# A change to a kernel

A Trainium2 kernel in raw Bass. Each change is traced through the code before it is run; then its result is given, and at the end why.

## The inputs

From the reference program:

~~~python
D_MODEL = 1024
BATCH = 1
SEQ = 512
DEPTH = 2
CHUNK = 64
N_MEM = 256
SB_HEADS = 8
SB_HEAD_DIM = 64
SB_WIDTH = SB_HEADS * SB_HEAD_DIM
SB_BLOCK = 128
CV_WIDTH = D_MODEL // 2
CV_KERNEL = 31
SC_WIDTH = D_MODEL // 2
SC_KERNEL = 3
N_BRANCH = 3
OFF_SB = 0
OFF_CV = OFF_SB + 3 * SB_WIDTH
OFF_SC = OFF_CV + 2 * CV_WIDTH
OFF_GATE = OFF_SC + 3 * SC_WIDTH
IN_WIDTH = OFF_GATE + N_BRANCH * D_MODEL
XA_HEADS = 4
XA_HEAD_DIM = D_MODEL // XA_HEADS
PEER_HEADS = 8
N_KEYS = 128
N_EXPERTS = N_KEYS * N_KEYS
PEER_KEY_DIM = 128
PEER_TOPK = 16
PEER_BLOCK = 128
kernel_name = "hybrid_sb_conformer_shortconv_peer_block"
_drawn_inputs = setup_inputs
def setup_inputs(seed: int = 0) -> dict:
    key = jax.random.key(seed)
    ks = jax.random.split(key, 24)
    f32 = jnp.float32
    nrm = lambda k, shape, s: jax.random.normal(k, shape, f32) * s
    gain = lambda k, shape: 1.0 + 0.01 * jax.random.normal(k, shape, f32)
    L, D = DEPTH, D_MODEL
    return {
        "x": jax.random.normal(ks[0], (BATCH, SEQ, D), f32),
        "mem": jax.random.normal(ks[1], (BATCH, N_MEM, D), f32),
        "norm_mix_g": gain(ks[2], (L, D)),
        "w_in": nrm(ks[3], (L, D, IN_WIDTH), D ** -0.5),
        "conv_dw_w": nrm(ks[4], (L, CV_KERNEL, CV_WIDTH), CV_KERNEL ** -0.5),
        "conv_dw_b": nrm(ks[5], (L, CV_WIDTH), 0.01),
        "conv_ln_g": gain(ks[6], (L, CV_WIDTH)),
        "conv_ln_b": nrm(ks[7], (L, CV_WIDTH), 0.01),
        "sc_w": nrm(ks[8], (L, SC_KERNEL, SC_WIDTH), SC_KERNEL ** -0.5),
        "w_branch": nrm(ks[9], (L, N_BRANCH, SB_WIDTH, D), SB_WIDTH ** -0.5),
        "b_gate": nrm(ks[10], (L, N_BRANCH * D), 0.01),
        "w_out": nrm(ks[11], (L, D, D), D ** -0.5),
        "norm_xa_g": gain(ks[12], (L, D)),
        "norm_mem_g": gain(ks[13], (L, D)),
        "xa_wq": nrm(ks[14], (L, D, D), D ** -0.5),
        "xa_wkv": nrm(ks[15], (L, D, 2 * D), D ** -0.5),
        "xa_wo": nrm(ks[16], (L, D, D), D ** -0.5),
        "norm_ffn_g": gain(ks[17], (L, D)),
        "peer_wq": nrm(ks[18], (L, D, PEER_HEADS * 2 * PEER_KEY_DIM), D ** -0.5),
        "peer_keys": nrm(ks[19], (L, PEER_HEADS, 2, N_KEYS, PEER_KEY_DIM), PEER_KEY_DIM ** -0.5),
        "peer_u": nrm(ks[20], (L, N_EXPERTS, D), D ** -0.5),
        "peer_v": nrm(ks[21], (L, N_EXPERTS, D), PEER_HEADS ** -0.5),
        "final_g": gain(ks[22], (D,)),
    }
def setup_inputs(seed=0):
    import zlib
    import numpy as np
    out = dict(_drawn_inputs(seed))
    spreads = {}
    factors = {'conv_ln_g': 3.082,
     'conv_ln_b': 3.306,
     'b_gate': 3.616,
     'norm_xa_g': 5.547,
     'norm_mem_g': 4.755,
     'final_g': 31.926,
     'norm_ffn_g': 3.615}
    for name, (base, spread) in spreads.items():
        noise = np.random.default_rng([zlib.crc32(name.encode()), seed]).standard_normal(out[name].shape)
        drawn = base * np.exp(spread * noise) if base else spread * noise
        out[name] = __import__('jax').numpy.asarray(drawn.astype(out[name].dtype))
    for name, factor in factors.items():
        out[name] = (out[name] * factor).astype(out[name].dtype)
    return out
~~~

## The kernel

This version passes the check below. Parts that the changes do not touch are left out, as marked.

~~~python
from contextlib import ExitStack
import concourse.bass as bass
from concourse import mybir
P = 128
T = 512
D = 1024
KC = D // P
LAYERS = 2
TB = T // P
N_MEM = 256
MB = N_MEM // P
SB_TILES = 4
# ... lines 13 to 17 left out
PH = 8
LISTS = 2 * PH
NK = 128
TOPK = 16
SEL = PH * TOPK
NEG = -3.0e38
# ... lines 24 to 29 left out
GT = P
DT = T - GT
DB = DT // P
FRONT = 12 + 8 + 12
BACK = 8 + 16 + 8 + 8 + 16
GATES = 3 * KC
PAIRS = NK // 2
FIRST = FRONT // 4 + KC + BACK // 4
GROUPS = P // 16
HALVES = 2 * GROUPS
LEAD = 10
# ... lines 41 to 47 stand in the diff
SELS = (SEL - SEL_EARLY) // (PAIRS // STEPS)
assert SEL_EARLY % GB == 0 and SELS % GB == 0
USES = FIRST + 4 * PAIRS // 4
G1 = FRONT // 4 + KC
ROUNDED = [KC - 1 + 8 + USES - FIRST] * 3 + [8 + USES - FIRST]
STREAM = 4 * PAIRS
HROWS = 16
ROUNDS = 2 * KC
F32 = mybir.dt.float32
F32R = mybir.dt.float32r
BF16 = mybir.dt.bfloat16
# ... lines 59 to 61 left out
AX = mybir.AxisListType
ZW = [T - P * sb for sb in range(TB)]
ZO = [0, 512, 1024, 896]
ZCOLS = sum(ZW)
CONSTS = ("ident", "ones", "negones", "tri", "iota", "negmask", "iota16")
def build_trunk(nc, xT, memT, par_d, const_d, front_d, gates_d, branch_d, back_d, keys_d, expert_d, up_rows, down_rows, outT):
    gate_d = nc.dram_tensor("gate_table", (DB * GROUPS, P, NK, 16), F32, kind="Internal").ap()
    early_d = nc.dram_tensor("early_gelu", (2 * EARLY, P, DT), F32, kind="Internal").ap()
    ctx = ExitStack()
    with ctx:
        def sem(name):
            return ctx.enter_context(nc.semaphore(name))
        top = [(nc.sbuf_base + 63) // 64 * 64]
        def region(size):
            at = top[0]
            top[0] += (size + 31) // 32 * 32
            return at
        def place(name, at, shape, dt):
            return nc.alloc_sbuf_tensor_at(name, [P] + list(shape), dt, offset=at)
# ... lines 81 to 84 left out
        WHI, WLO = region(RING * 4), region(RING * 4)
        whi = place("whi", WHI, [RING], F32R)
        wlo = place("wlo", WLO, [RING], F32R)
        TAIL = 4 * 1024 * 4
        early = (place("early0", RAW + TAIL, [DT], F32), place("early1", WHI + TAIL, [DT], F32))
        selT = place("selT", WLO + TAIL, [3, P], F32)
        h = place("h", region(KC * T * 4), [KC, T], F32)
        XHI, XLO = region(KC * T * 4), region(KC * T * 4)
        xhi = place("xhi", XHI, [KC, T], F32R)
        xlo = place("xlo", XLO, [KC, T], F32R)
        xtok = place("xtok", XHI, [KC, T], F32)[:, :, 0:GT]
        acc = place("acc", XLO, [KC, T], F32)[:, :, 0:GT]
        E = region(24 * T * 4)
        bhi = place("bhi", E, [12, T], F32R)
        blo = place("blo", E + 12 * T * 4, [12, T], F32R)
        sp = place("sp", E + 4 * T * 4, [ZCOLS], F32)
        soft = place("soft", E + 16 * T * 4, [ZCOLS], F32)
        mhi = place("mhi", E + 8192, [KC, N_MEM], F32R)
        mlo = place("mlo", E + 16384, [KC, N_MEM], F32R)
        xvT = place("xvT", E + 24576, [KC, N_MEM], F32)
        xkT = place("xkT", E + 32768, [KC, N_MEM], F32)
        xv = place("xv", E + 40960, [MB, D], F32)
        ohi = place("ohi", E, [KC, T], F32R)
        olo = place("olo", E + 16384, [KC, T], F32R)
# ... lines 109 to 113 left out
        vtok = place("vtok", F + 24576, [TB, T], F32)
        sc_c = place("sc_c", F, [T], F32)
        sc_o = place("sc_o", F + 2048, [T], F32)
        yt = place("yt", F + 8192, [2, T], F32)
        mghi = place("mghi", F, [KC, T], F32R)
        mglo = place("mglo", F + 16384, [KC, T], F32R)
        xqT = place("xqT", F, [KC, T], F32)
        prob = place("prob", F + 16384, [2, TB * N_MEM], F32)
        probT = place("probT", F + 24576, [MB, T], F32)
        gbuf = place("gbuf", E, [2, NK, 16], F32)
        cand = place("cand", E + 16384, [PH, TOPK * TOPK], F32)
        onehot2 = place("onehot2", E + 24576, [HROWS, NK], F32)
        gtile = place("gtile", E, [2, DB * GROUPS, QUAD, 16], F32)
        act_e = place("act_e", E + 24576, [2, 2, DT], F32)
# ... lines 128 to 139 stand in the diff
        vals = place("vals", E + 65536 + 8192, [TB, LISTS, TOPK], F32)
        inds = place("inds", E + 65536 + 12288, [TB, LISTS, TOPK], U32)
        eh = place("eh", E + 65536 + 4096, [2, 2, DT], F32R)
        el = place("el", E + 65536 + 4096 + 2 * 2 * DT * 4, [2, 2, DT], F32R)
        const = place("const", region(6 * 512 + 64), [6 * P + TOPK], F32)
        identb = place("identb", region(256), [P], BF16)
        negmaskb = place("negmaskb", region(256), [P], BF16)
        par = place("par", region(PAR_COLS * 4), [PAR_COLS], F32)
        std = place("std", region(T * 4), [T], F32)
        SQ = region(4 * T * 4)
        sq = place("sq", SQ, [2, T], F32)
        xf = place("xf", SQ + 2 * T * 4, [2, T], F32)
        sg = place("sg", SQ, [3, T], F32)
        pqT = place("pqT", SQ, [2, T], F32)
        rest = place("rest", SQ + 2 * T * 4, [TB, NK], F32)
        UP = region(SB_TILES * (T + 30) * 4 + (T + 2) * 4)
# ... lines 156 to 162 stand in the diff
        ps = ctx.enter_context(nc.psum_tensor("ps", [P, 8, T], F32))
        def acc_bank(tb, half):
            return 2 + 2 * tb + half
        def dot_col(e):
            return small[:, 8 + e % GB:9 + e % GB]
        def gelu_col(e):
            return small[:, 12 + e % GB:13 + e % GB]
        def coef_col(e):
            return small[:, 16 + e % GB:17 + e % GB]
        base_col = small[:, 60:61]
        OUT_BANK = (0, 1, 2, 4, 6, 3, 5, 0)
        def cst(name, w=P):
            k = CONSTS.index(name) * P
            return const[:, k:k + w]
# ... lines 177 to 179 left out
        loaded = [sem(f"loaded{s}") for s in range(4)]
        rounded = [sem(f"rounded{s}") for s in range(4)]
        split = [sem(f"split{s}") for s in range(4)]
        used = [sem(f"used{s}") for s in range(4)]
        x_loaded, par_loaded, const_loaded, mem_loaded, keys_loaded = (
            sem(n) for n in ("x_loaded", "par_loaded", "const_loaded", "mem_loaded", "keys_loaded"))
        consts_ready = sem("consts_ready")
        sq_ready, sq_used, std_ready, xf_ready, xhi_ready, xlo_ready = (
            sem(n) for n in ("sq_ready", "sq_used", "std_ready", "xf_ready", "xhi_ready", "xlo_ready"))
        h_ready = sem("h_ready")
        qkv_copied, vt_done, vt_copied = sem("qkv_copied"), sem("vt_done"), sem("vt_copied")
        z_done, ln_ready, sp_ready, c_done, a_ready, y_done = (
            sem(n) for n in ("z_done", "ln_ready", "sp_ready", "c_done", "a_ready", "y_done"))
        yhi_ready, ylo_ready = sem("yhi_ready"), sem("ylo_ready")
        cv_sig, cv_u, conv_ready = sem("cv_sig"), sem("cv_u"), sem("conv_ready")
        mu_done, dev_ready, dsq_ready, var_done, ln_std, ln_scaled, chi_ready, clo_ready = (
            sem(n) for n in ("mu_done", "dev_ready", "dsq_ready", "var_done", "ln_std", "ln_scaled", "chi_ready", "clo_ready"))
        sc_copied, sc_cx, sc_y, shi_ready, slo_ready = (
            sem(n) for n in ("sc_copied", "sc_cx", "sc_y", "shi_ready", "slo_ready"))
        gate_sig, br_done, br_used, mlo_ready = (sem(n) for n in ("gate_sig", "br_done", "br_used", "mlo_ready"))
        kv_copied, xvt_done, xvt_copied, xq_copied = (sem(n) for n in ("kv_copied", "xvt_done", "xvt_copied", "xq_copied"))
        xs_done, xs_neg, xs_exp, xs_norm, xt_done, xt_copied, xo_done, xohi_ready, xolo_ready = (
            sem(n) for n in ("xs_done", "xs_neg", "xs_exp", "xs_norm", "xt_done", "xt_copied", "xo_done", "xohi_ready", "xolo_ready"))
# ... lines 203 to 208 stand in the diff
        early_stored = [sem(f"early_stored{s}") for s in range(2)]
        w_ready, eh_ready, el_ready = (sem(n) for n in ("w_ready", "eh_ready", "el_ready"))
        gt_loaded = [sem(f"gt_loaded{k}") for k in range(2)]
        act_loaded = [sem(f"act_loaded{k}") for k in range(2)]
        xt_turned, xtok_hi, gidx_ready = sem("xt_turned"), sem("xtok_hi"), sem("gidx_ready")
        u_loaded = [sem(f"u_loaded{k}") for k in range(GB)]
        v_loaded = [sem(f"v_loaded{k}") for k in range(GB)]
        dot_done, coef_ready, axpy_done = sem("dot_done"), sem("coef_ready"), sem("axpy_done")
        down_done, acc_out, acc_out2, acc_turned, h_final = (sem(n) for n in ("down_done", "acc_out", "acc_out2", "acc_turned", "h_final"))
        out_ready, out_stored = sem("out_ready"), sem("out_stored")
        block = ctx.enter_context(nc.Block())
# ... lines 220 to 222 left out
        def _(sp_):
# ... lines 224 to 226 left out
            def feed(s, L, use, row, src, width=1024):
                at = eng.snap(row)
                n = eng.snap(L * USES + use)
                eng.wait_ge(split[s], n)
                eng.dma_start(raw[:, SLOT[s]:SLOT[s] + width], src[at]).then_inc(loaded[s], 16)
            with eng.Fori(0, LAYERS) as L:
# ... lines 233 to 243 left out
                XB = (BACK - LISTS) // 4
# ... lines 245 to 247 left out
                for s in range(4):
                    feed(s, L, G1 + XB, L * BACK + (s + BACK - LISTS), back_d)
                lay = eng.snap(L * 1)
                eng.wait_ge(h_ready, (L + 1) * ROUNDS)
                eng.dma_start(keys[:, :, :], keys_d[lay]).then_inc(keys_loaded, 16)
# ... lines 253 to 285 left out
        def _(pool):
# ... lines 287 to 295 left out
            def low(s, L, count):
                a, b = SLOT[s], SLOT[s] + 1024
                pool.wait_ge(rounded[s], L * ROUNDED[s] + count)
                eng.tensor_tensor(wlo[:, a:b], raw[:, a:b], whi[:, a:b].bitcast(F32), ALU.subtract).then_inc(split[s], 1)
# ... lines 300 to 337 left out
        def _(act):
            A = nc.scalar.activation
# ... lines 340 to 357 left out
            def load_gates(j, q):
                at = act.snap(j * (2 * STEPS) + QUAD * q)
                act.dma_start(gtile[:, q % 2, :, :, :], gate_d[:, :, bass.ds(at, QUAD), :].rearrange("h p a t -> p h a t")).then_inc(gt_loaded[q % 2], 16)
            def load_acts(j, r):
                at = act.snap(j * (2 * STEPS) + 2 * r)
# ... lines 363 to 365 left out
            with act.Fori(0, LAYERS) as L:
# ... lines 367 to 439 left out
                def xq_copy(i):
                    panel(i % 4, L, base + 4 + i // 4)
                    A(xqT[:, i, :], ps[:, 2 + i % 2, :], ACT.Copy, scale=XA_DH ** -0.5).then_inc(xq_copied, 1)
                    round_panel(i % 4, L, base + 4 + i // 4 + 1)
                def xv_copy():
                    for m in range(MB):
                        act.wait_ge(xvt_done, L * MB + m + 1)
                        A(xv[:, m, :], ps[:, 4 + 2 * m:6 + 2 * m, :].rearrange("p a b -> p (a b)"), ACT.Copy).then_inc(xvt_copied, 1)
                def xs_exps(hd):
                    act.wait_ge(xs_neg, L * XA_HEADS + hd + 1)
                    for tb in range(TB):
                        a = 8 + 4 * (hd % 2) + tb
                        A(prob[:, hd % 2, tb * N_MEM:(tb + 1) * N_MEM],
                          ps[:, tb // 2, (tb % 2) * N_MEM:(tb % 2 + 1) * N_MEM],
                          ACT.Exp, bias=small[:, a:a + 1], accum_out=small[:, a + 8:a + 9]).then_inc(xs_exp, 1)
                def xt_copies(hd):
                    act.wait_ge(xo_done, L * (XA_HEADS * 2) + hd * 2)
                    for m in range(MB):
                        act.wait_ge(xt_done, L * (XA_HEADS * MB) + hd * MB + m + 1)
                        A(probT[:, m, :], ps[:, 4 + m, :], ACT.Copy).then_inc(xt_copied, 1)
                def xo_copies(hd):
                    for c in range(2):
                        act.wait_ge(xo_done, L * (XA_HEADS * 2) + hd * 2 + c + 1)
                        A(ohi[:, 2 * hd + c, :], ps[:, 6 + c, :], ACT.Copy).then_inc(xohi_ready, 1)
# ... lines 464 to 480 left out
                xs_exps(3)
                xo_copies(2)
                xt_copies(3)
                xo_copies(3)
                act.wait_ge(h_ready, (L + 1) * ROUNDS)
                norm(L, 3, lambda c: h[:, c, :], T, xhi)
                for l in range(LISTS):
                    panel(l % 4, L, base + 8 + l // 4)
                    if l >= 2:
                        act.wait_ge(score_done, L * LISTS + l - 1)
                    A(pqT[:, l % 2, :], ps[:, l % 4, :], ACT.Copy).then_inc(pq_copied, 1)
# ... lines 492 to 499 stand in the diff
                        A(early[m][:, :], ps[:, 5 + m, 0:DT], ACT.Gelu).then_inc(early_ready[m], 1)
# ... lines 501 to 507 stand in the diff
                def row_copies(b, k):
                    y = b * GROUPS + k // 2
                    if k % 2 == 0:
                        act.wait_ge(g_stored[y % 2], (L * (DB * GROUPS // 2) + y // 2) * 16)
# ... lines 512 to 517 stand in the diff
                    act.drain()
                    at = act.snap(j * SELS + (L * 0 + e))
# ... lines 520 to 535 stand in the diff
                    if b + 1 < DB:
                        pick_turn(b + 2)
                    else:
                        for s in range(2):
                            act.wait_ge(g_stored[s], (L + 1) * (DB * GROUPS // 2 * 16))
                        act.nop(nofuse=True)
                        load_gates(L * 0, 0)
                        load_gates(L * 0, 1)
# ... lines 544 to 549 stand in the diff
                        for m in range(2):
                            s = 2 * (r % 2) + m
                            if not (first and r < 2):
                                panel(s, L, j * (STEPS // 2) + (FIRST + PAIRS // 2 + r // 2 - 1))
                                round_panel(s, L, j * (STEPS // 2) + (FIRST + PAIRS // 2 + r // 2))
                        act.wait_ge(w_ready, L * PAIRS + j * STEPS + (r + 1))
                        A(eh[:, r % 2, :, :], weighted[:, :, :], ACT.Copy).then_inc(eh_ready, 1)
                        if first and r == 2:
                            for m in range(2):
                                act.wait_ge(early_stored[m], (L + 1) * (EARLY * 16))
                            act.nop(nofuse=True)
                        if not last or r + 2 < STEPS:
# ... lines 562 to 564 left out
                        while e < SEL_EARLY + SELS * (r + 1) // STEPS:
                            coef(e, j)
                            e += 1
                steps(L * 0, True, False)
                with act.Fori(1, PAIRS // STEPS - 1) as j:
                    steps(j, False, False)
                steps(L * 0 + (PAIRS // STEPS - 1), False, True)
                for half in range(2):
                    for tb in range(2):
                        act.wait_ge(down_done, L * (2 * DB - 1) + half * DB + tb + 1)
                        A(accd[:, tb, half * T:(half + 1) * T], ps[:, acc_bank(tb, half), :], ACT.Copy).then_inc(acc_out, 1)
            norm(LAYERS, 0, lambda c: h[:, c, :], T, None, LAYERS * KC)
        @block.vector
        def _(dve):
            V = nc.vector
            TT, TS, STT = V.tensor_tensor, V.tensor_scalar, V.scalar_tensor_tensor
# ... lines 581 to 583 left out
            def low(n):
                s = n % 4
                a = SLOT[s]
                dve.wait_ge(rounded[s], L * ROUNDED[s] + ((KC - 1 if s < 3 else 0) + 8 + n // 4 + 1))
                TT(wlo[:, a:a + 1024], raw[:, a:a + 1024], whi[:, a:a + 1024].bitcast(F32), ALU.subtract).then_inc(split[s], 1)
# ... lines 589 to 591 left out
            def norm(L, k, src, w, g, lo, hi):
# ... lines 593 to 595 left out
                def low(c):
                    dve.wait_ge(xhi_ready, L * NORMS + k * KC + c + 1)
                    TT(lo[:, c, :], xf[:, c % 2, 0:w], hi[:, c, :].bitcast(F32), ALU.subtract).then_inc(xlo_ready, 1)
# ... lines 599 to 616 left out
            with dve.Fori(0, LAYERS) as L:
# ... lines 618 to 626 left out
                def taps(ct, lo, hi):
                    for k in range(lo, hi):
                        drain()
                        w = pc("cw", ct * CV_TAPS + k)
                        if k == 0:
                            ins = TS(conv[:, ct, :], upad[:, ct, 0:T], w, pc("cb", ct), ALU.mult, ALU.add)
                        else:
                            ins = STT(out=conv[:, ct, :], in0=upad[:, ct, k:k + T], scalar=w, in1=conv[:, ct, :], op0=ALU.mult, op1=ALU.add)
# ... lines 635 to 682 left out
                for ct in range(SB_TILES):
                    dve.wait_ge(chi_ready, L * SB_TILES + ct + 1)
                    TT(blo[:, 4 + ct, :], conv[:, ct, :], bhi[:, 4 + ct, :].bitcast(F32), ALU.subtract).then_inc(clo_ready, 1)
                drain()
                def merge(dt, order, last):
                    for n, b in enumerate(order):
# ... lines 689 to 693 left out
                        TT(sg[:, b, :], ps[:, 3 + b, :], sg[:, b, :], ALU.mult).then_inc(br_used, 1)
                        if n:
                            drain()
                            TT(sg[:, 0, :], sg[:, 0, :], sg[:, b, :], ALU.add)
                    drain()
                    V.tensor_copy(mghi[:, dt, :], sg[:, 0, :])
                    drain()
                    TT(mglo[:, dt, :], sg[:, 0, :], mghi[:, dt, :].bitcast(F32), ALU.subtract).then_inc(mlo_ready, 1)
# ... lines 702 to 705 left out
                def residual(use, part=range(KC)):
                    for i in part:
                        panel(i % 4, L, use + i // 4)
                        TT(h[:, i, :], h[:, i, :], ps[:, i % 4, :], ALU.add).then_inc(h_ready, 1)
# ... lines 710 to 715 left out
                def softmax(hd):
                    a = 8 + 4 * (hd % 2)
                    dve.wait_ge(xs_done, L * XA_HEADS + hd + 1)
                    V.tensor_reduce(small[:, a + 16:a + 20], ps[:, 0:2, :].rearrange("p a (b m) -> p (a b) m", b=2), AX.X, ALU.max)
                    drain()
                    TS(small[:, a:a + 4], small[:, a + 16:a + 20], -1.0, None, ALU.mult).then_inc(xs_neg, 1)
                    dve.wait_ge(xs_exp, (L * XA_HEADS + hd + 1) * TB)
                    V.reciprocal(small[:, a + 24:a + 28], small[:, a + 8:a + 12])
                    drain()
                    for tb in range(TB):
                        TS(prob[:, hd % 2, tb * N_MEM:(tb + 1) * N_MEM], prob[:, hd % 2, tb * N_MEM:(tb + 1) * N_MEM],
                           small[:, a + 24 + tb:a + 25 + tb], None, ALU.mult).then_inc(xs_norm, 1)
                for hd in range(XA_HEADS + 1):
                    if hd < XA_HEADS:
                        softmax(hd)
                    if hd:
                        for c in range(2 * hd - 2, 2 * hd):
                            dve.wait_ge(xohi_ready, L * KC + c + 1)
# ... lines 734 to 739 stand in the diff
                    for tb in range(TB):
                        V.max(vals[:, tb, l, 0:8], scores[tb])
                    drain()
                    for tb in range(TB):
                        V.match_replace(rest[:, tb, :], vals[:, tb, l, 0:8], scores[tb], NEG)
                    for tb in range(TB):
                        V.max_index(inds[:, tb, l, 0:8], vals[:, tb, l, 0:8], scores[tb]).then_inc(score_used, 1)
                    drain()
                    for tb in range(TB):
                        V.max(vals[:, tb, l, 8:16], rest[:, tb, :])
                    drain()
                    for tb in range(TB):
                        V.max_index(inds[:, tb, l, 8:16], vals[:, tb, l, 8:16], rest[:, tb, :])
# ... lines 753 to 803 stand in the diff
                                           op0=ALU.mult, op1=ALU.add, accum_out=dot_col(e)).then_inc(dot_done, 1)
                def axpy(e):
# ... lines 806 to 856 stand in the diff
                            drain()
                    if b + 1 < DB:
                        drain()
                        pick_gaps(b + 2)
                    for m in range(2):
                        low(2 * (i + HALVES) + m)
                    if b + 1 < DB:
                        pick_shares(b + 2, eidx[:, 2, :]).then_inc(pick_ready, 1)
                    for m in range(2):
# ... lines 866 to 872 stand in the diff
                    dve.wait_ge(act_loaded[k], (L * (PAIRS // 2) + r // 2 + 1) * 16)
# ... lines 874 to 893 stand in the diff
                    else:
                        dve.wait_ge(down_done, L * (2 * DB - 1) + 3)
                    V.tensor_copy(accd[:, 2, half * T:(half + 1) * T], ps[:, acc_bank(2, half), :]).then_inc(acc_out2, 1)
                for c in range(KC):
                    dve.wait_ge(acc_turned, L * KC + c + 1)
                    TT(h[:, c, :], h[:, c, :], ps[:, OUT_BANK[c], :], ALU.add).then_inc(h_final, 1)
            dve.wait_ge(std_ready, LAYERS * 4 + 1)
            V.reciprocal(std[:, :], std[:, :])
            drain()
            for c in range(KC):
                STT(out=h[:, c, :], in0=h[:, c, :], scalar=pc("fin_g", c), in1=std[:, :], op0=ALU.mult, op1=ALU.mult).then_inc(out_ready, 1)
        @block.tensor
        def _(pe):
            MM, TR = nc.tensor.matmul, nc.tensor.transpose
            def linear(s, L, use, out, ahi, alo, chunks=range(KC), w0=0, done=None, part=None, each=None, t0=0):
                part = part or range(len(chunks))
                if part[0] == 0:
                    pe.wait_ge(split[s], L * USES + use + 1)
                for i in part:
# ... lines 913 to 916 left out
                    for n, (w, x) in enumerate(((whi, ahi), (whi, alo), (wlo, ahi))):
                        ins = MM(out, w[:, a:a + P], x[:, c, t0:], start=(i == 0 and n == 0), stop=(i == len(chunks) - 1 and n == 2))
                if part[-1] == len(chunks) - 1:
                    ins.then_inc(used[s] if done is None else done, 1)
            def norm(L, k, w):
                for c in range(KC):
                    pe.wait_ge(sq_ready, L * NORMS + k * KC + c + 1)
                    MM(ps[:, 7, 0:w], cst("ones"), sq[:, c % 2, 0:w], start=(c == 0), stop=(c == KC - 1)).then_inc(sq_used, 1)
            pe.wait_ge(consts_ready, 4)
            pe.nop(nofuse=True)
            with pe.Fori(0, LAYERS) as L:
# ... lines 928 to 935 left out
                for b in range(TB):
                    for t in range(SB_TILES):
                        ins = TR(ps[:, 4 + b, t * P:(t + 1) * P], vT[:, t, b * P:(b + 1) * P], cst("ident"))
                    ins.then_inc(vt_done, 1)
                pe.wait_ge(vt_copied, (L + 1) * TB)
# ... lines 941 to 951 left out
                for hd in range(SB_HEADS):
                    r, tile = 64 * (hd % 2), hd // 2
                    pe.wait_ge(a_ready, L * SB_HEADS + hd)
                    for sb in range(TB):
                        z = zps[:, ZO[sb]:ZO[sb] + ZW[sb]]
                        MM(z, kT[r:r + 64, tile, sb * P:(sb + 1) * P], qT[r:r + 64, tile, sb * P:T], start=(sb != 3), stop=False, skip_group_check=True)
                        ins = MM(z[:, 0:P], identb[:, :], negmaskb[:, :], start=False, stop=False, skip_group_check=True)
# ... lines 959 to 962 left out
                    for sb in range(TB - 1, -1, -1):
# ... lines 964 to 966 left out
                        ins = MM(z, cst("tri"), sp[:, ZO[sb]:ZO[sb] + ZW[sb]], start=False, stop=True, skip_group_check=True)
# ... lines 968 to 971 left out
                    for sb in range(TB):
                        ins = MM(ps[r:r + 64, 7, sb * P:T], vtok[:, sb, hd * 64:(hd + 1) * 64], soft[:, ZO[sb]:ZO[sb] + ZW[sb]],
# ... lines 974 to 983 left out
                for ct in range(SB_TILES):
                    ins = MM(ps[:, 6, :], cst("ones"), conv[:, ct, :], start=(ct == 0), stop=(ct == SB_TILES - 1))
# ... lines 986 to 1026 left out
                def xa_scores(hd):
                    pe.wait_ge(xs_exp, (L * XA_HEADS + hd) * TB)
                    pe.wait_ge(xq_copied, L * KC + 2 * hd + 2)
                    for tb in range(TB):
                        for c in range(2):
                            ins = MM(ps[:, tb // 2, (tb % 2) * N_MEM:(tb % 2 + 1) * N_MEM],
                                     xqT[:, 2 * hd + c, tb * P:(tb + 1) * P], xkT[:, 2 * hd + c, :], start=(c == 0), stop=(c == 1))
                    ins.then_inc(xs_done, 1)
                def xa_turn(hd):
                    pe.wait_ge(xs_norm, (L * XA_HEADS + hd + 1) * TB)
                    pe.wait_ge(xt_copied, L * (XA_HEADS * MB) + hd * MB)
                    for m in range(MB):
                        for tb in range(TB):
                            a = tb * N_MEM + m * P
                            ins = TR(ps[:, 4 + m, tb * P:(tb + 1) * P], prob[:, hd % 2, a:a + P], cst("ident"))
                        ins.then_inc(xt_done, 1)
                def xa_out(hd):
                    pe.wait_ge(xt_copied, L * (XA_HEADS * MB) + (hd + 1) * MB)
                    pe.wait_ge(xolo_ready, L * KC + 2 * hd)
                    for c in range(2):
                        for m in range(MB):
                            ins = MM(ps[:, 6 + c, :], xv[:, m, (2 * hd + c) * P:(2 * hd + c + 1) * P], probT[:, m, :], start=(m == 0), stop=(m == MB - 1))
# ... lines 1049 to 1053 left out
                for m in range(MB):
                    for c in range(KC):
                        ins = TR(ps[:, 4 + 2 * m + c // 4, (c % 4) * P:(c % 4 + 1) * P], xvT[:, c, m * P:(m + 1) * P], cst("ident"))
# ... lines 1057 to 1099 left out
                def score(l):
# ... lines 1101 to 1103 left out
                    for tb in range(TB):
                        ins = MM(ps[:, 4 + l % 4, tb * NK:(tb + 1) * NK], pqT[:, l % 2, tb * P:(tb + 1) * P], keys[:, l, :], start=True, stop=True)
# ... lines 1106 to 1111 left out
                for n, x in enumerate((xhi, xlo)):
                    for c in range(KC):
                        ins = TR(ps[:, 2 * n + c // 4, (c % 4) * P:(c % 4 + 1) * P], x[:, c, 0:GT].bitcast(F32), cst("ident"))
                    ins.then_inc(xt_turned, 1)
                def early_pair(i, parity, use):
                    for m in range(2):
                        pe.wait_ge(early_ready[m], L * EARLY + i)
                        linear(2 * parity + m, L, FIRST + use, ps[:, 5 + m, 0:DT], xhi, xlo, t0=GT)
                def turn(t):
                    pe.wait_ge(pick_ready, L * DB + t)
                    for q in range(3):
                        ins = TR(ps[:, 4, q * P:(q + 1) * P], eidx[:, q, :], cst("ident"))
# ... lines 1124 to 1132 left out
                for b in range(DB):
                    at = LEAD + b * BLOCK
# ... lines 1135 to 1151 left out
                def down(r, parity, use, first=False, last=False):
                    pe.wait_ge(el_ready, L * PAIRS + r + 1)
                    for m in range(2):
                        s = 2 * parity + m
                        pe.wait_ge(split[s], L * USES + use + (FIRST + PAIRS // 2 + 1))
                        for half in range(2):
                            a = SLOT[s] + half * T
                            for tb in range(DB):
                                w = slice(tb * P, (tb + 1) * P)
                                for q, (x, v) in enumerate(((eh, whi), (eh, wlo), (el, whi))):
                                    ins = MM(ps[:, acc_bank(tb, half), :], x[:, parity, m, w], v[:, a:a + T],
# ... lines 1163 to 1174 left out
                for c in range(KC):
# ... lines 1176 to 1180 left out
                    for t in range(TB):
                        ins = TR(ps[:, OUT_BANK[c], t * P:(t + 1) * P], accd[:, t - 1, c * P:(c + 1) * P] if t else acc[:, c, :], cst("ident"))
                    ins.then_inc(acc_turned, 1)
            norm(LAYERS, 0, T)
def kernel(**inputs):
# ... lines 1186 to 1209 left out
    low = (i[:, None] >= i[None, :]).astype(np.float32)
    const = np.concatenate([
        np.eye(P, dtype=np.float32), np.ones((P, P), np.float32), -np.ones((P, P), np.float32),
        -low, np.tile(i, (P, 1)), low * np.float32(-1e30), np.tile(i[:TOPK], (P, 1))], axis=1)
    L = LAYERS
# ... lines 1215 to 1240 left out
~~~

## The check

Each version is built for the chip and then run in the instruction-level simulator with its race detector on. The run must end, and the outputs must be finite and agree with the reference within bounds. A version can fail by a data race, a semaphore race, a deadlock, NaN or inf, wrong values, a read of memory that it has not written, or a refusal by the build. The simulator fills memory that was never written with NaN and refuses most reads of bytes that still belong to an earlier tile. The race detector takes semaphore waits and drains, with what follows from them, as order. Queue order serves between TensorE's matmuls and transposes, except in the row-tile case below; on another engine it does not order a compute instruction's write after an earlier compute instruction's read, whatever the distance. It also counts as data races, when nothing orders them, two engines on one PSUM bank and 32-partition quadrant, reads included; two matmuls from different row tiles of one tiling mode into one bank and quadrant; and two Pool instructions in which different Q7 cores both read or both write the same 16 partitions, the cores being counted from each operand's start partition. A wait on an engine's compute instruction covers its earlier compute instructions. Most reads of SBUF or PSUM bytes last written under another tensor's name are refused, padding included.

## Change 1, to the kernel above

~~~diff
--- before.py
+++ after.py
@@ -41,7 +41,8 @@
 BLOCK = HALVES + 2
 EARLY = PAIRS
 assert LEAD + DB * BLOCK == EARLY
-SEL_EARLY = DB * HALVES
+SELS_OF = (1, 1, 2)
+SEL_EARLY = sum(SELS_OF) * HALVES
 GB = 4
 QUAD = 8
 STEPS = 16
@@ -128,12 +129,12 @@
         accd = place("accd", E, [DB, D], F32)
         ubuf = place("ubuf", E + 32768, [GB, KC, GT], F32)
         vbuf = place("vbuf", E + 49152, [GB, KC, GT], F32)
-        keys = place("keys", E + 65536, [LISTS, NK], F32)
+        keys = place("keys", E, [LISTS, NK], F32)
         gidx = place("gidx", E + 65536, [SEL], U32)
         gsel = place("gsel", E + 65536 + 512, [SEL], F32)
         weighted = place("weighted", E + 65536 + 1024, [2, DT], F32)
         S = E + 65536 + 4096
-        picks = place("picks", S, [SEL], F32)
+        picks2 = (place("picks0", S, [SEL], F32), place("picks1", S + 3584, [SEL], F32))
         pick_i = place("pick_i", S + 512, [SEL], U32)
         rank = place("rank", S + 1024, [2, SEL], U32)
         eidx = place("eidx", S + 2048, [3, SEL], F32)
@@ -156,7 +157,7 @@
         upad = place("upad", UP, [SB_TILES, T + 30], F32)
         cpad = place("cpad", UP + SB_TILES * (T + 30) * 4, [T + 2], F32)
         mem = place("mem", UP, [KC, N_MEM], F32)
-        lookup = place("lookup", UP, [2, TOPK, TOPK], F32)
+        lookup = place("lookup", UP, [2, 2 * TOPK, TOPK], F32)
         small = place("small", region(64 * 4), [64], F32)
         assert top[0] <= nc.sbuf_usable_end, (top[0], nc.sbuf_usable_end)
         onehot1 = place("onehot1", SQ, [HROWS, NK], F32)
@@ -203,6 +204,7 @@
         pq_copied, score_done, score_used, top_ready = (sem(n) for n in ("pq_copied", "score_done", "score_used", "top_ready"))
         pick_diff, pick_exp, pick_ready, selT_done, selT_ready = (
             sem(n) for n in ("pick_diff", "pick_exp", "pick_ready", "selT_done", "selT_ready"))
+        hot_ready = sem("hot_ready")
         rows_ready, rows_free, g_copied = (sem(n) for n in ("rows_ready", "rows_free", "g_copied"))
         g_stored = [sem(f"g_stored{k}") for k in range(2)]
         early_ready = [sem(f"early_ready{s}") for s in range(2)]
@@ -492,8 +494,11 @@
                     round_panel(l % 4, L, base + 8 + l // 4 + 1)
                 act.wait_ge(xt_turned, L * 2 + 1)
                 A(xtok, ps[:, 0:2, :].rearrange("p a (b n) -> p (a b) n", n=GT), ACT.Copy).then_inc(xtok_hi, 1)
-                def early_pair(i):
+                def early_pair(i, sels=()):
                     for m in range(2):
+                        if m:
+                            for e in sels:
+                                coef(e)
                         n = 2 * i + m
                         panel(n % 4, L, FIRST + n // 4)
                         act.wait_ge(early_stored[m], (L * EARLY + i) * 16)
@@ -501,7 +506,7 @@
                         round_panel(n % 4, L, FIRST + n // 4 + 1)
                 def pick_weights(t):
                     act.wait_ge(pick_diff, L * TB + t + 1)
-                    A(picks[:, :], picks[:, :], ACT.Exp).then_inc(pick_exp, 1)
+                    A(picks2[t % 2][:, :], picks2[t % 2][:, :], ACT.Exp).then_inc(pick_exp, 1)
                 def pick_turn(t):
                     act.wait_ge(selT_done, L * DB + t)
                     A(selT[:, :, :].rearrange("p a b -> p (a b)"), ps[:, 4, 0:3 * P], ACT.Copy).then_inc(selT_ready, 1)
@@ -512,6 +517,10 @@
                     for q in range(2 * k, 2 * k + 2):
                         act.wait_ge(rows_free, (L * DB + b) * P + (4 * q + 4 + HROWS))
                         A(gbuf[:, y % 2, :, 4 * (q % 4):4 * (q % 4) + 4], ps[:, q % 4, :].rearrange("p (t n) -> p n t", t=4), ACT.Copy).then_inc(g_copied, 1)
+                def shares(b, k):
+                    act.wait_ge(hot_ready, L * (DB * HALVES) + b * HALVES + k + 1)
+                    for t in range(8 * k, 8 * k + 8):
+                        A(onehot1[:, t % HROWS, :], onehot1[:, t % HROWS, :], ACT.Copy, scale=selT[:, 2, t:t + 1]).then_inc(rows_ready, 1)
                 def coef(e, j=0):
                     act.wait_ge(dot_done, L * SEL + j * SELS + (e + 1))
                     A(gelu_col(e), dot_col(e), ACT.Gelu)
@@ -520,16 +529,25 @@
                     A(coef_col(e), gelu_col(e), ACT.Copy, scale=gsel[:, bass.ds(at, 1)]).then_inc(coef_ready, 1)
                 for i in range(LEAD):
                     early_pair(i)
-                    if i == 3 or i == 7:
+                    if i == 2 or i == 7:
                         pick_weights(i // 4)
                     if i == LEAD - 2:
                         pick_turn(1)
+                e = 0
                 for b in range(DB):
                     i = LEAD + b * BLOCK
+                    shares(b, 0)
+                    if b == 0:
+                        for _ in range(SELS_OF[0]):
+                            coef(e)
+                            e += 1
                     for k in range(HALVES):
-                        early_pair(i + k)
-                        coef(b * HALVES + k)
+                        new = range(e, e + SELS_OF[b]) if k + 1 < HALVES else range(e, e)
+                        early_pair(i + k, new)
+                        e = new.stop
                         row_copies(b, k)
+                        if k + 1 < HALVES:
+                            shares(b, k + 1)
                         if k == HALVES - 2 and b + 1 < DB:
                             pick_weights(b + 2)
                     early_pair(i + HALVES)
@@ -544,6 +562,10 @@
                         load_acts(L * 0, 0)
                         load_acts(L * 0, 1)
                     early_pair(i + HALVES + 1)
+                    if b + 1 < DB:
+                        for _ in range(SELS_OF[b + 1]):
+                            coef(e)
+                            e += 1
                 def steps(j, first, last):
                     e = SEL_EARLY
                     for r in range(STEPS):
@@ -734,6 +756,56 @@
                             TT(olo[:, c, :], ps[:, 6 + c % 2, :], ohi[:, c, :].bitcast(F32), ALU.subtract).then_inc(xolo_ready, 1)
                 residual(FRONT // 4 + KC + 8)
                 norm(L, 3, lambda c: h[:, c, :], T, "ffn_g", xlo, xhi)
+                def pick(t, k):
+                    picks = picks2[t % 2]
+                    drain()
+                    if k % 4 < 2:
+                        hd = k // 4 * 2 + k % 4
+                        a, z = slice(hd * TOPK, hd * TOPK + 8), slice(hd * TOPK + 8, (hd + 1) * TOPK)
+                        c3 = cand[:, hd, :].rearrange("p (i j) -> p i j", i=TOPK)
+                        TT(c3, vals[:, t, 2 * hd, :].unsqueeze(2).to_broadcast([P, TOPK, TOPK]),
+                           vals[:, t, 2 * hd + 1, :].unsqueeze(1).to_broadcast([P, TOPK, TOPK]), ALU.add)
+                        drain()
+                        V.max(picks[:, a], cand[:, hd, :])
+                        drain()
+                        V.max_index(pick_i[:, a], picks[:, a], cand[:, hd, :])
+                        V.match_replace(cand[:, hd, :], picks[:, a], cand[:, hd, :], NEG)
+                        drain()
+                        V.max(picks[:, z], cand[:, hd, :])
+                        drain()
+                        V.max_index(pick_i[:, z], picks[:, z], cand[:, hd, :])
+                        return
+                    two = slice(k // 4 * 2 * TOPK, (k // 4 * 2 + 2) * TOPK)
+                    l4 = lookup[:, :, :, :].rearrange("p q (h k) j -> p q h k j", h=2)
+                    i4 = inds[:, t, k // 4 * 4:k // 4 * 4 + 4, :].rearrange("p (h q) j -> p q h j", q=2)
+                    def chosen(q):
+                        TT(l4[:, q], l4[:, q], i4[:, q].unsqueeze(2).to_broadcast([P, 2, TOPK, TOPK]), ALU.mult)
+                    if k % 4 == 2:
+                        TS(rank[:, 0, two], pick_i[:, two], 4, None, ALU.logical_shift_right)
+                        TS(rank[:, 1, two], pick_i[:, two], TOPK - 1, None, ALU.bitwise_and)
+                        drain()
+                        TT(lookup[:, :, :, :], rank[:, :, two].unsqueeze(3).to_broadcast([P, 2, 2 * TOPK, TOPK]),
+                           cst("iota16", TOPK).unsqueeze(1).unsqueeze(1).to_broadcast([P, 2, 2 * TOPK, TOPK]), ALU.is_equal)
+                        drain()
+                        chosen(0)
+                    else:
+                        chosen(1)
+                        drain()
+                        V.tensor_reduce(eidx[:, 0:2, two], lookup[:, :, :, :], AX.X, ALU.add)
+                def pick_gaps(t):
+                    p3 = picks2[t % 2][:, :].rearrange("p (h k) -> p h k", k=TOPK)
+                    V.tensor_copy(small[:, 40:48], p3[:, :, 0])
+                    drain()
+                    TT(p3, p3, small[:, 40:48].unsqueeze(2).to_broadcast([P, PH, TOPK]), ALU.subtract).then_inc(pick_diff, 1)
+                def pick_shares(t, out):
+                    p3 = picks2[t % 2][:, :].rearrange("p (h k) -> p h k", k=TOPK)
+                    dve.wait_ge(pick_exp, L * TB + t + 1)
+                    V.tensor_reduce(small[:, 48:56], p3, AX.X, ALU.add)
+                    drain()
+                    V.reciprocal(small[:, 40:48], small[:, 48:56])
+                    drain()
+                    return TT(out.rearrange("p (h k) -> p h k", k=TOPK), p3,
+                              small[:, 40:48].unsqueeze(2).to_broadcast([P, PH, TOPK]), ALU.mult)
                 for l in range(LISTS):
                     hold(score_done, L * LISTS + l + 1)
                     scores = [ps[:, 4 + l % 4, tb * NK:(tb + 1) * NK] for tb in range(TB)]
@@ -753,51 +825,8 @@
                     if l >= LISTS - 4:
                         low(l - (LISTS - 4))
                     drain()
-                def pick(t, k):
-                    hd = k // 2
-                    a, z = slice(hd * TOPK, hd * TOPK + 8), slice(hd * TOPK + 8, (hd + 1) * TOPK)
-                    both = slice(hd * TOPK, (hd + 1) * TOPK)
-                    drain()
-                    if k % 2 == 0:
-                        c3 = cand[:, hd, :].rearrange("p (i j) -> p i j", i=TOPK)
-                        TT(c3, vals[:, t, 2 * hd, :].unsqueeze(2).to_broadcast([P, TOPK, TOPK]),
-                           vals[:, t, 2 * hd + 1, :].unsqueeze(1).to_broadcast([P, TOPK, TOPK]), ALU.add)
-                        drain()
-                        V.max(picks[:, a], cand[:, hd, :])
-                        drain()
-                        V.max_index(pick_i[:, a], picks[:, a], cand[:, hd, :])
-                        V.match_replace(cand[:, hd, :], picks[:, a], cand[:, hd, :], NEG)
-                        drain()
-                        V.max(picks[:, z], cand[:, hd, :])
-                        drain()
-                        V.max_index(pick_i[:, z], picks[:, z], cand[:, hd, :])
-                    else:
-                        TS(rank[:, 0, both], pick_i[:, both], 4, None, ALU.logical_shift_right)
-                        TS(rank[:, 1, both], pick_i[:, both], TOPK - 1, None, ALU.bitwise_and)
-                        drain()
-                        for q in range(2):
-                            TT(lookup[:, q, :, :], rank[:, q, both].unsqueeze(2).to_broadcast([P, TOPK, TOPK]),
-                               cst("iota16", TOPK).unsqueeze(1).to_broadcast([P, TOPK, TOPK]), ALU.is_equal)
-                        drain()
-                        for q in range(2):
-                            TT(lookup[:, q, :, :], lookup[:, q, :, :],
-                               inds[:, t, 2 * hd + q, :].unsqueeze(1).to_broadcast([P, TOPK, TOPK]), ALU.mult)
-                        drain()
-                        for q in range(2):
-                            V.tensor_reduce(eidx[:, q, both], lookup[:, q, :, :], AX.X, ALU.add)
-                p3 = picks[:, :].rearrange("p (h k) -> p h k", k=TOPK)
-                def pick_gaps(t):
-                    V.tensor_copy(small[:, 40:48], p3[:, :, 0])
-                    drain()
-                    TT(p3, p3, small[:, 40:48].unsqueeze(2).to_broadcast([P, PH, TOPK]), ALU.subtract).then_inc(pick_diff, 1)
-                def pick_shares(t, out):
-                    dve.wait_ge(pick_exp, L * TB + t + 1)
-                    V.tensor_reduce(small[:, 48:56], p3, AX.X, ALU.add)
-                    drain()
-                    V.reciprocal(small[:, 40:48], small[:, 48:56])
-                    drain()
-                    return TT(out.rearrange("p (h k) -> p h k", k=TOPK), p3,
-                              small[:, 40:48].unsqueeze(2).to_broadcast([P, PH, TOPK]), ALU.mult)
+                    if l >= LISTS // 2:
+                        pick(0, l - LISTS // 2)
                 def dot(e):
                     dve.wait_ge(u_loaded[e % GB], (L * (SEL // GB) + e // GB + 1) * 16)
                     V.tensor_tensor_reduce(out=ubuf[:, e % GB, :, :], in0=ubuf[:, e % GB, :, :], in1=xtok, scale=1.0, scalar=0.0,
@@ -806,51 +835,56 @@
                     dve.wait_ge(v_loaded[e % GB], (L * (SEL // GB) + e // GB + 1) * 16)
                     dve.wait_ge(coef_ready, L * SEL + e + 1)
                     STT(out=acc, in0=vbuf[:, e % GB, :, :], scalar=coef_col(e), in1=acc, op0=ALU.mult, op1=ALU.add).then_inc(axpy_done, 1)
-                for k in range(HALVES):
-                    pick(0, k)
-                    if k == HALVES - 1:
+                n = 0
+                for t, k in [(0, k) for k in range(LISTS // 2, HALVES)] + [(1, k) for k in range(HALVES)]:
+                    pick(t, k)
+                    n += 1
+                    if (t, k) == (0, HALVES - 1):
                         drain()
                         STT(out=eidx[:, 2, :], in0=eidx[:, 0, :], scalar=float(NK), in1=eidx[:, 1, :], op0=ALU.mult, op1=ALU.add)
                         pick_gaps(0)
                         drain()
                         TS(gidx[:, :], eidx[:, 2, :], base_col, None, ALU.add).then_inc(gidx_ready, 1)
-                    if k % 4 == 3:
-                        low(4 + k // 4 * 2)
-                        low(5 + k // 4 * 2)
-                drain()
-                TS(base_col, base_col, float(NK * NK), None, ALU.add)
-                dve.wait_ge(xtok_hi, L + 1)
-                dve.wait_ge(xt_turned, L * 2 + 2)
-                TT(xtok, xtok, ps[:, 2:4, :].rearrange("p a (b n) -> p (a b) n", n=GT), ALU.add)
-                V.memset(acc, 0.0)
-                pick_shares(0, gsel[:, :])
-                for k in range(HALVES):
-                    pick(1, k)
-                    if k == HALVES - 1:
+                        drain()
+                        TS(base_col, base_col, float(NK * NK), None, ALU.add)
+                        dve.wait_ge(xtok_hi, L + 1)
+                        dve.wait_ge(xt_turned, L * 2 + 2)
+                        TT(xtok, xtok, ps[:, 2:4, :].rearrange("p a (b n) -> p (a b) n", n=GT), ALU.add)
+                        V.memset(acc, 0.0)
+                    if (t, k) == (1, HALVES - 1):
                         drain()
                         pick_gaps(1)
-                    if k % 4 == 3:
-                        low(12 + k // 4 * 2)
-                        low(13 + k // 4 * 2)
+                    if n % 3 == 0:
+                        low(2 * (n // 3 + 1))
+                        low(2 * (n // 3 + 1) + 1)
+                    if n == 12:
+                        pick_shares(0, gsel[:, :])
                 pick_shares(1, eidx[:, 2, :]).then_inc(pick_ready, 1)
-                def onehots(b, k, part):
-                    for t in range(8 * k + part.start, 8 * k + part.stop):
-                        dve.wait_ge(rows_free, (L * DB + b) * P + (t + 1))
-                        TS(onehot2[:, t % HROWS, :], cst("iota"), selT[:, 1, t:t + 1], None, ALU.is_equal)
-                        TS(onehot1[:, t % HROWS, :], cst("iota"), selT[:, 0, t:t + 1], selT[:, 2, t:t + 1],
-                           ALU.is_equal, ALU.mult).then_inc(rows_ready, 1)
+                def onehots(b, k):
+                    at = 8 * k % HROWS
+                    dve.wait_ge(rows_free, (L * DB + b) * P + (8 * k + 8))
+                    for q, hot in ((1, onehot2), (0, onehot1)):
+                        ins = TT(hot[:, at:at + 8, :], selT[:, q, 8 * k:8 * k + 8].unsqueeze(2).to_broadcast([P, 8, NK]),
+                                 cst("iota").unsqueeze(1).to_broadcast([P, 8, NK]), ALU.is_equal)
+                    ins.then_inc(hot_ready, 1)
+                def axpys(sels):
+                    for n, x in enumerate(sels):
+                        if n:
+                            drain()
+                        axpy(x)
+                e, old = 0, range(0)
                 for b in range(DB):
                     i = LEAD + b * BLOCK
                     hold(selT_ready, L * DB + b + 1)
                     for k in range(HALVES):
-                        e = b * HALVES + k
                         low(2 * (i + k))
-                        dot(e)
-                        onehots(b, k, range(0, 4))
+                        onehots(b, k)
+                        new = range(e, e + SELS_OF[b])
+                        for x in new:
+                            dot(x)
                         low(2 * (i + k) + 1)
-                        onehots(b, k, range(4, 8))
-                        if e:
-                            axpy(e - 1)
+                        axpys(old)
+                        old, e = new, new.stop
                         if b + 1 < DB:
                             pick(b + 2, k)
                         else:
@@ -866,7 +900,6 @@
                         low(2 * (i + HALVES + 1) + m)
                 def by_group(x):
                     return x.rearrange("p m (h t) -> p m h t", t=16)
-                e = SEL_EARLY
                 for r in range(PAIRS):
                     k, q = r % 2, r // 4 % 2
                     drain()
@@ -874,20 +907,17 @@
                     dve.wait_ge(gt_loaded[q], (L * (PAIRS // 8) + r // 8 + 1) * 16)
                     TT(by_group(weighted[:, :, :]), by_group(act_e[:, k, :, :]),
                        gtile[:, q, :, 2 * (r % 4):2 * (r % 4) + 2, :].rearrange("p h m t -> p m h t"), ALU.mult).then_inc(w_ready, 1)
-                    first = e
-                    while e < SEL_EARLY + (SEL - SEL_EARLY) * (r + 1) // PAIRS:
-                        dot(e)
-                        e += 1
+                    new = range(e, SEL_EARLY + (SEL - SEL_EARLY) * (r + 1) // PAIRS)
+                    for x in new:
+                        dot(x)
                     low(2 * PAIRS + 2 * r)
                     dve.wait_ge(eh_ready, L * PAIRS + r + 1)
                     TT(el[:, k, :, :], weighted[:, :, :], eh[:, k, :, :].bitcast(F32), ALU.subtract).then_inc(el_ready, 1)
                     low(2 * PAIRS + 2 * r + 1)
-                    for n in range(first - 1, e - 1):
-                        axpy(n)
-                        if n + 2 < e:
-                            drain()
+                    axpys(old)
+                    old, e = new, new.stop
                 drain()
-                axpy(SEL - 1)
+                axpys(old)
                 for half in range(2):
                     if half:
                         panel(3, L, USES - 1)
~~~

### Trace

1. The hunks in order.
- Constants: `SELS_OF = (1, 1, 2)`, `SEL_EARLY` from 48 to 64.
- Places: `keys` from E+65536 to E (8192 bytes); `picks` becomes two 512-byte buffers at S and S+3584 (S = E+69632); `lookup` grows from 2048 to 4096 bytes at UP.
- Semaphore: new `hot_ready`.
- ACT: `early_pair` runs coefs between m=0 and m=1; `pick_weights(0)` moves from i=3 to i=2; new `shares` scales `onehot1` in place and increments `rows_ready`; coefs run one half ahead.
- DVE: `pick` handles two heads per four calls; the first 8 calls run inside the list loop; the next 24 form one loop; `onehots` becomes two TTs; dots and axpys are grouped as `new` and `old`.

2. Constants. 16·(1+1+2) = 64, so `SELS` = (128-64)//4 = 16, and both asserts hold modulo 4. The PAIRS loop takes one selection per r, as ACT's `SEL_EARLY + SELS * (r + 1) // STEPS` does. The Pool gather lines are left out; nothing is assumed of them beyond in-order rings of 4.

3. Does `keys` at E overwrite live data? E..E+8192 last held `ohi`, read by the output matmuls. The load follows `eng.wait_ge(h_ready, (L + 1) * ROUNDS)`, and each residual waits for its PE panel, so those reads are over. The later writer of E is `gbuf` in `row_copies`, behind `rows_free`, which PE raises after its scores. This closes.

4. `picks1` covers S+3584..S+4096. `eidx` ends at S+3584 and `vals` begins at E+73728 = S+4096, so it fits exactly. `eh` later covers it, after `w_ready`, which follows every pick on DVE. S lies in old `prob` bytes, whose PE reads precede the residual panels that DVE waited for. `cand` at E+16384 lies on `olo`, covered by the same panels. `lookup` stays within the 8192 bytes of `mem`, whose use ended before the attention.

5. Is data complete for `pick(0, l - 8)`? At l=8, k=0 takes head 0, lists 0 and 1. At l=10, k=2 and 3 use lists 0..3. At l=15, k=7 finishes heads 2 and 3, lists 4..7. Then k=8..15 run after all lists. The `drain()` before the call orders `vals` and `inds`.

6. Shapes. `rank[:, :, two].unsqueeze(3)` gives [P,2,32,16] with iota16 alike: three free dimensions. The Trainium skill gives the tensor-tensor layout as three 3-D patterns, with partitions counted apart as active channels, so these fit. `l4[:, q]` is [P,2,16,16]; list index 4·(k//4)+2h+q is 2·head+q. The reduce goes [P,2,32,16] to [P,2,32]. `pick` begins with `drain()`, so chosen(1), the reduce and the next `lookup` overwrite are ordered.

7. Does parity protect picks? `pick(2, ...)` writes picks0 after `pick_shares(0)` at n=12, which waited `pick_exp`; `pick` drains first. `pick(3)` and picks1 follow `pick_shares(1)` likewise. `small[:, 40:48]` and [48:56] have drains between uses. `eidx` is rewritten by `pick(b + 2)` only after `hold(selT_ready...)`, hence after PE's turn.

8. Lead panels. n=3 gives low 4,5; n=6 gives 6,7; n=24 gives 18,19; block 0 starts at 20. low(n) needs ACT's pair (n-4)/2. ACT stops after pair 2 for `pick_diff` 1, which DVE raises at n=8 after low 4..7, needing pairs 0 and 1. n=12 needs pair 3 and `pick_exp` 1; ACT supplies both. ACT stops after pair 7, needing panels 14,15 (n=18), for `pick_diff` 2, raised at n=24 before low(18), which needs pair 7. No cycle. `gsel` is written at n=12, before dot(0), which `coef(0)` awaits.

9. One-hots. DVE waits base+8k+8. `row_copies` shows that `rows_free` runs HROWS ahead of consumption, so rows through 8k-9 are consumed, exactly the slots `at..at+7`. k=0, a middle k=7 (wait 64, slots 8..15) and k=15 (wait 128, consumed 112) all fit. Broadcasts are [P,8,128] on both inputs, and equality times weight equals the old fused op.

10. Who orders `onehot2` for PE, now that DVE no longer raises `rows_ready`? Its TT precedes the one carrying `hot_ready`; ACT awaits `L * (DB * HALVES) + b * HALVES + k + 1` (16 per block, 48 per layer) and raises `rows_ready` 8 times per half, the old total. The order carries through. The bank 2,3 read into `xtok` precedes hot_ready too.

11. ACT now reads selT itself: does `pick_turn(b + 2)` race with it? Queue order would not serve. But `row_copies(b, 15)` waits rows_free base+128+16, met only after PE consumed row 127, after `rows_ready` from the last share. That orders the reads before the write. The reads after a turn are ordered by selT_ready, DVE's hold and hot_ready.

12. Can the coefs ahead deadlock? At ACT k, after m=0, the coef of group k+1 needs DVE trip k+1. That needs low(2(i+k+1)), rounded in pair i+k-1; rows through 8k, already consumed because row_copies(k-1) passed; and axpys of group k-1, whose coefs came at ACT k-2. For b=0, k=0: dot(1) needs low 22 (pair 9) and rows_free 16. At k=14, `pick_weights` needs DVE's k=15: low 2(i+15) from pair i+13, coefs of group 14 from ACT k=13; shares 15 are already issued. All are behind ACT.

13. Block boundary: ACT's coefs after pair i+17 need DVE's next k=0, whose selT is turned and whose panel was rounded in pair i+16; the coefs do not wait on shares. Counts: ACT 1+15, 1+15, 2+30 = 64; DVE the same. DVE's `old` = (62, 63) is drained by axpys at r=0, their coefs done at ACT k=14. The last trip leaves 127 for the final `axpys(old)`.

14. Rings of 4 with groups of 2: before dot x and x+1, axpys through x-3 were issued, each awaiting its coef. Slot (x+1)%4 belonged to x-3, so dot_col is free. ACT's write of coef_col waits dot_done, which covers the earlier axpy. Accumulation into `acc` is separated by the drain in `axpys`, by pick's drain, by the printed drain in the else branch of block 2, and by each r's drain.

15. Weighing: no fault was found. The riskiest new access is ACT's in-place scaling of `onehot1` with selT as pointer; `act.wait_ge(hot_ready, ...)` and the `rows_free` waits close it. What remains is the unseen Pool gather order and PE row placement. The forecast is a pass.

Verdict before the run: it passes the check (chance of passing: 83 in 100).

### Result

The version passed the check.

## Why change 1 passed

A near version failed with a data race:

~~~text
RaceCondition: Single-core race (core 0)
WRITE(pick_i_98) without proper synchronization with prior op READ(keys_92) which is PE instruction #3224, but this WRITE is only synchronized with PE instructions through #3196.
Prior Instruction I-15762 :  PE Matmult out=[dt.float32@ps_set+2944:[[4096, 128], [1, 128]]] in=[dt.float32@keys_92_set+1152:[[2048, 128], [1, 128]], dt.float32@pqT_113_set+896:[[1024, 128], [1, 128]]] start_tensor_calc=True stop_tensor_calc=True tile_size=(128, 128) tile_position=(0, 0)  update:S[score_done]++1
[cut]
~~~

From that version to this one:

~~~diff
--- before.py
+++ after.py
@@ -130,5 +130,5 @@
         ubuf = place("ubuf", E + 32768, [GB, KC, GT], F32)
         vbuf = place("vbuf", E + 49152, [GB, KC, GT], F32)
-        keys = place("keys", E + 65536, [LISTS, NK], F32)
+        keys = place("keys", E, [LISTS, NK], F32)
         gidx = place("gidx", E + 65536, [SEL], U32)
         gsel = place("gsel", E + 65536 + 512, [SEL], F32)
~~~

The change runs `pick(0, l - LISTS // 2)` inside the list loop from l = 8, while PE is still scoring later lists out of `keys`. In this version `keys` occupies E to E+8192. The scratch `pick` writes lies elsewhere: `cand` at E+16384, the S buffers from E+69632, `lookup` at UP. The deciding line is `keys = place("keys", E, [LISTS, NK], F32)`.

The near version kept `keys` at E+65536 to E+73728. There `pick_i`, at S+512 = E+70144, sits 4608 bytes in, exactly list 9 (9·512). The message names that pair: element 1152 of `keys` is list 9, and the PSUM offset 2944 is bank 5, tb = 3. At l = 8 DVE has only `hold(score_done, L * LISTS + l + 1)`, which covers list 8 (under `picks`) but not list 9. Nothing orders the write after that matmul.

Before change 1 the same overlap was safe because `pick` followed the list loop, after the hold for list 15. The new place is clear on both sides: the load waits `h_ready`, and ACT's `gbuf` writes come after `act.wait_ge(xt_turned, L * 2 + 1)`, which PE raises after its scores. The rule, that different engines need a wait between a read and an overwrite, comes from the message and the skill pages.

On a chip. No chip run of this version is shown, and a pass in the simulator leaves that open.

The trace in hindsight. The forecast was right, but the trace never names the hazard that the move of `keys` removes. Step 3 clears the new home of `keys`, and step 4 clears S only against "old `prob` bytes"; together they leave no overlap, without setting `pick` beside PE's unfinished scoring.

Step 12 has one false count: "rows through 8k, already consumed". `row_copies(k-1)` waits for 8k+16, so 8k rows are consumed, through row 8k-1; the wait still suffices. Step 5 also places k=3 at l=10; `pick(0, l - LISTS // 2)` runs it at l=11, and the lists it uses are complete by then all the same.

Step 3's "PE raises after its scores" and step 4's place of `prob` rest on left-out lines. The pass settles, for the simulator, the doubts on Pool gather order and PE row placement.

To carry over. When work is moved into a loop in which another engine is still reading a buffer, compare the byte range of every scratch tensor the moved work writes with that buffer, and check which iteration's reads the loop's wait covers.
